# A change to a kernel

A Trainium2 kernel in Tile. Each change is traced through the code before it is run; then its result is given, and at the end why.

## The inputs

From the reference program:

~~~python
D_MODEL = 1024
BATCH = 1
SEQ = 1024
DEPTH = 1
HEAD_DIM = 64
CONV_CH = 256
CONV_WIDTH = 31
N_Q_HEADS = 12
N_KV_HEADS = 4
Q_PER_KV = N_Q_HEADS // N_KV_HEADS
NSA_WIDTH = N_Q_HEADS * HEAD_DIM
MIX_WIDTH = CONV_CH + NSA_WIDTH
KV_WIDTH = N_KV_HEADS * HEAD_DIM
CMP_LEN = 32
CMP_STRIDE = 16
CMP_HIDDEN = 256
SEL_BLOCK = 64
SEL_TOPK = 8
WINDOW = 512
Q_BLOCK = 64
N_BRANCH = 3
FORCED_BONUS = 1000.0
D_FF = -(-8 * D_MODEL // (3 * 256)) * 256
IN_COLS = 2 * CONV_CH + NSA_WIDTH + 6 * KV_WIDTH + N_BRANCH * N_Q_HEADS
EPS = 1e-6
kernel_name = "hymba_conformer_nsa_alibi_trunk"
_drawn_inputs = setup_inputs
def setup_inputs(seed: int = 0) -> dict:
    key = jax.random.key(seed)
    ks = jax.random.split(key, 20)
    f32 = jnp.float32
    def nrm(k, shape, scale):
        return jax.random.normal(k, shape, f32) * scale
    return {
        "x": nrm(ks[0], (BATCH, SEQ, D_MODEL), 1.0),
        "attn_norm": 1.0 + nrm(ks[1], (DEPTH, D_MODEL), 0.05),
        "w_in": nrm(ks[2], (DEPTH, D_MODEL, IN_COLS), D_MODEL ** -0.5),
        "conv_w": nrm(ks[3], (DEPTH, CONV_WIDTH, CONV_CH), CONV_WIDTH ** -0.5),
        "conv_b": nrm(ks[4], (DEPTH, CONV_CH), 0.01),
        "conv_ln_g": 1.0 + nrm(ks[5], (DEPTH, CONV_CH), 0.05),
        "conv_ln_b": nrm(ks[6], (DEPTH, CONV_CH), 0.01),
        "cmp_k_pe": nrm(ks[7], (DEPTH, CMP_LEN, HEAD_DIM), 0.1),
        "cmp_k_w1": nrm(ks[8], (DEPTH, CMP_LEN, HEAD_DIM, CMP_HIDDEN), (CMP_LEN * HEAD_DIM) ** -0.5),
        "cmp_k_w2": nrm(ks[9], (DEPTH, CMP_HIDDEN, HEAD_DIM), CMP_HIDDEN ** -0.5),
        "cmp_v_pe": nrm(ks[10], (DEPTH, CMP_LEN, HEAD_DIM), 0.1),
        "cmp_v_w1": nrm(ks[11], (DEPTH, CMP_LEN, HEAD_DIM, CMP_HIDDEN), (CMP_LEN * HEAD_DIM) ** -0.5),
        "cmp_v_w2": nrm(ks[12], (DEPTH, CMP_HIDDEN, HEAD_DIM), CMP_HIDDEN ** -0.5),
        "w_out": nrm(ks[13], (DEPTH, MIX_WIDTH, D_MODEL), MIX_WIDTH ** -0.5),
        "ffn_norm": 1.0 + nrm(ks[14], (DEPTH, D_MODEL), 0.05),
        "w_gate_up": nrm(ks[15], (DEPTH, D_MODEL, 2 * D_FF), D_MODEL ** -0.5),
        "w_down": nrm(ks[16], (DEPTH, D_FF, D_MODEL), D_FF ** -0.5),
        "final_norm": 1.0 + nrm(ks[17], (D_MODEL,), 0.05),
    }
def setup_inputs(seed=0):
    import zlib
    import numpy as np
    out = dict(_drawn_inputs(seed))
    spreads = {}
    factors = {'conv_b': 8.0,
     'conv_ln_g': 2.922,
     'conv_ln_b': 21.595,
     'cmp_k_pe': 38.743,
     'cmp_v_pe': 2.899}
    for name, (base, spread) in spreads.items():
        noise = np.random.default_rng([zlib.crc32(name.encode()), seed]).standard_normal(out[name].shape)
        drawn = base * np.exp(spread * noise) if base else spread * noise
        out[name] = jnp.asarray(drawn.astype(out[name].dtype))
    for name, factor in factors.items():
        out[name] = (out[name] * factor).astype(out[name].dtype)
    return out
~~~

## The kernel

This version passes the check below.

~~~python
import math
from contextlib import ExitStack
import numpy as np
import concourse.bass as bass
import concourse.tile as tile
from concourse import mybir
from concourse.masks import make_identity
from concourse._compat import with_exitstack
F32 = mybir.dt.float32
F32R = mybir.dt.float32r
AF = mybir.ActivationFunctionType
ALU = mybir.AluOpType
AX = mybir.AxisListType
PSUM = bass.MemoryType.PSUM
P = 128
T = 1024
DM = 1024
NT = T // P
KT = DM // P
CONV = 256
WIDTH = 31
HEADS = 12
GROUPS = 4
REP = HEADS // GROUPS
HD = 64
DFF = 2816
NF = DFF // P
EPS = 1e-6
SCALE = HD ** -0.5
BIG = 2.0 ** 96
BIG_C = 2.0 ** 104
CLAMP = 2.0 ** 90
FORCED = 1000.0
NEG = -1.0e30
C_Q = 2 * CONV
C_KC = C_Q + HEADS * HD
C_VC = C_KC + 256
C_KS = C_VC + 256
C_VS = C_KS + 256
C_KW = C_VS + 256
C_VW = C_KW + 256
C_G = C_VW + 256
WCH = 1096
def _slopes(n):
    def pow2(m):
        start = 2.0 ** (-8.0 / m)
        return [start ** (i + 1) for i in range(m)]
    c = 2 ** math.floor(math.log2(n))
    s = pow2(n) if c == n else pow2(c) + pow2(2 * c)[0::2][: n - c]
    return [float(v) for v in np.asarray(s, dtype=np.float32)]
SLOPES = _slopes(HEADS)
RATIO_B = 1.2
RATIO_C = 1.0
RATIO_D = 1.3
LEAD_D = -20.0
FIRST_B = 48
CMP_AT = (3, 6, 9, 12, 15, 18, 21, 24, 28, 32, 36, 40)
CMP_LAT = 3
CMP_PRE = 2
LEAD = 7.0
MIXLAT = 6.0
CMP_LAT2 = 2
@with_exitstack
def tile_hymba(ctx: ExitStack, tc, x, attn_norm, w_in, conv_w, conv_b, conv_ln_g, conv_ln_b,
               cmp_k_pe, cmp_k_w1, cmp_k_w2, cmp_v_pe, cmp_v_w1, cmp_v_w2,
               w_out, ffn_norm, w_gate_up, w_down, final_norm, out):
    nc = tc.nc
    dve, act, pool, pe, sp = nc.vector, nc.scalar, nc.gpsimd, nc.tensor, nc.sync
    def open_pool(name, side):
        stack = ExitStack()
        return stack, stack.enter_context(tc.tile_pool(name=name, bufs=1, side=side, reuse_waits="tile"))
    cp = ctx.enter_context(tc.tile_pool(name="const", bufs=1, side="left"))
    wp = ctx.enter_context(tc.tile_pool(name="weights", bufs=3, side="left"))
    ps = ctx.enter_context(tc.tile_pool(name="psum", bufs=4, space=PSUM))
    BANKS = {"s": 2, "t": 2, "o": 2, "z": 2}
    def bank(name, tag="z"):
        return ps.tile([P, 512], F32, tag=tag, name=name, bufs=BANKS[tag])
    q_d = tc.dram_tile([2, HEADS * HD, T], F32, name="q_d")
    ks_d = tc.dram_tile([2, 256, T], F32, name="ks_d")
    kw_d = tc.dram_tile([2, 256, T], F32, name="kw_d")
    vs_d = tc.dram_tile([T, GROUPS, P], F32, name="vs_d")
    vw_d = tc.dram_tile([T, GROUPS, P], F32, name="vw_d")
    mix_d = tc.dram_tile([2, DM, T], F32, name="mix_d")
    hot_d = tc.dram_tile([16, T], F32, name="hot_d")
    bias_d = tc.dram_tile([GROUPS, 16, 512], F32, name="bias_d")
    pc_d = tc.dram_tile([GROUPS, 4, P, 2 * REP * P], F32, name="pc_d")
    ident = cp.tile([P, P], F32, name="ident")
    make_identity(nc, ident)
    mhalf = cp.tile([P, 1], F32, name="mhalf")
    dve.memset(mhalf, -0.5)
    qsc = cp.tile([P, HEADS // 2], F32, name="qsc")
    for h in range(HEADS):
        pool.memset(qsc[(h % 2) * HD:(h % 2 + 1) * HD, h // 2:h // 2 + 1], -SCALE / SLOPES[h])
    gates = cp.tile([P, NT, 36], F32, name="gates")
    kc = cp.tile([P, GROUPS, 2, 64], F32R, name="kc")
    vcs = cp.tile([P, GROUPS, 2, HD], F32R, name="vcs")
    base = cp.tile([P, T + 640], F32, name="base")
    MM = 0.216
    def run(gen):
        for _ in gen:
            pass
    def weave(main, fill, ratio, lead=0.0):
        due = -lead
        for d in main:
            if d < 0:
                return
            due += d * ratio
            while due > 0:
                d2 = next(fill, None)
                if d2 is None:
                    break
                due -= d2
    class Feed:
        def __init__(self, loads, depth=3):
            self.loads, self.out, self.n, self.depth = loads, [], 0, depth
        def ahead(self, upto):
            while len(self.out) < min(upto, len(self.loads)):
                self.out.append(self.loads[len(self.out)]())
        def get(self, held=0):
            self.n += 1
            self.ahead(self.n - held + self.depth - 1)
            return self.out[self.n - 1]
    turn = [0, "z"]
    def acc_bank(name):
        turn[0] += 1
        return bank(name, turn[1][turn[0] % len(turn[1])])
    def load_w(parts, a, b, eng=pool):
        raw = wp.tile([P, WCH], F32, tag="raw", name="w_raw", bufs=2)
        hi = wp.tile([P, WCH], F32R, tag="whi", name="w_hi")
        lo = wp.tile([P, WCH], F32R, tag="wlo", name="w_lo")
        n = a * b
        v = raw[:, :n].rearrange("p (k c) -> p k c", k=a)
        for c, src in parts:
            sp.dma_start(v[:, :, c:c + src.shape[-1]], src.rearrange("(k p) c -> p k c", p=P))
        act.copy(hi[:, :n], raw[:, :n])
        eng.tensor_sub(lo[:, :n], raw[:, :n], hi[:, :n].bitcast(F32))
        return (hi[:, :n].rearrange("p (k c) -> p k c", k=a), lo[:, :n].rearrange("p (k c) -> p k c", k=a))
    def split(hi, lo, src):
        act.copy(hi, src)
        dve.tensor_sub(lo, src, hi.bitcast(F32))
    def norm_rows(dst, src, grow, p, tmp):
        ss = p.tile([P, 1], F32, tag="ss", name="ss", bufs=4)
        act.activation(tmp, src, AF.Square, accum_out=ss)
        rs = p.tile([P, 1], F32, tag="rs", name="rs", bufs=4)
        dve.tensor_scalar(rs, ss, 1.0 / DM, EPS, op0=ALU.mult, op1=ALU.add)
        pool.tensor_tensor(rs, rs, mhalf, op=ALU.pow)
        dve.scalar_tensor_tensor(dst, src, rs, grow, op0=ALU.mult, op1=ALU.mult)
    def transpose_tile(src, hhi, hlo, col, tag="t"):
        for jj in range(2):
            b = bank("tp", tag)
            for k in range(4):
                pe.transpose(b[:, k * P:(k + 1) * P], src[:, (jj * 4 + k) * P:(jj * 4 + k + 1) * P], ident)
            b3 = b.rearrange("p (k t) -> p k t", k=4)
            split(hhi[:, jj * 4:jj * 4 + 4, col:col + P], hlo[:, jj * 4:jj * 4 + 4, col:col + P], b3)
    pq_stack, pq = open_pool("pq", "right")
    p1_stack, p1 = open_pool("p1", "left")
    p2_stack, p2 = open_pool("p2", "left")
    pa_stack, pa = open_pool("pa", "right")
    def a4(name):
        return pa.tile([P, DM], F32, tag="a4", name=name, bufs=3)
    def t3(shape, dt, name, bufs=3):
        return pq.tile(shape, dt, tag=name, name=name, bufs=bufs)
    hhi = [p.tile([P, KT, 512], F32R, name=f"hhi{h}") for h, p in enumerate((pa, p1))]
    hlo = [p.tile([P, KT, 512], F32R, name=f"hlo{h}") for h, p in enumerate((pa, p1))]
    xts = []
    for t in range(NT):
        if t < 4:
            if t % 2 == 0:
                x2 = pa.tile([P, 2, DM], F32, tag="xc", name="xt", bufs=2)
            xts.append(x2[:, t % 2, :])
        elif t < 6:
            if t % 2 == 0:
                x2 = p2.tile([P, 2, DM], F32, tag="y", name="xt")
            xts.append(x2[:, t % 2, :])
        else:
            xts.append(p2.tile([P, DM], F32, tag="cacc", name="xt", bufs=2))
        sp.dma_start(xts[t], x[0, t * P:(t + 1) * P, :])
        if t == 0:
            grow = a4("grow")
            sp.dma_start(grow, attn_norm[0].partition_broadcast(P))
    for t in range(NT):
        xt = xts[t]
        xn = a4("xn")
        norm_rows(xn, xt, grow, pa, xn)
        transpose_tile(xn, hhi[t // 4], hlo[t // 4], (t % 4) * P)
    rows = a4("rows")[:, :P]
    dve.memset(rows, 0.0)
    sp.dma_start(rows[0:62, :], conv_w[0].rearrange("w (a c) -> (w a) c", a=2))
    sp.dma_start(rows[62:64, :], conv_b[0].rearrange("(a c) -> a c", a=2))
    sp.dma_start(rows[64:66, :], conv_ln_g[0].rearrange("(a c) -> a c", a=2))
    sp.dma_start(rows[66:68, :], conv_ln_b[0].rearrange("(a c) -> a c", a=2))
    sp.dma_start(rows[68:84, :], cmp_k_pe[0].rearrange("(j l) d -> j (l d)", l=2))
    sp.dma_start(rows[84:100, :], cmp_v_pe[0].rearrange("(j l) d -> j (l d)", l=2))
    rt = bank("rt", "t")
    pe.transpose(rt[:, :P], rows, ident)
    cols = p1.tile([P, P], F32, name="cols")
    dve.tensor_copy(cols, rt[:, :P])
    cb = pq.tile([P, NT, 64], F32, name="cb")
    pool.iota(cb, pattern=[[P, NT], [-16, 64]], base=0, channel_multiplier=1,
              allow_small_or_imprecise_dtypes=True)
    pool.tensor_scalar(cb, cb, -15.5, None, op0=ALU.add)
    pool.affine_select(cb, cb, pattern=[[P, NT], [-16, 64]], compare_op=ALU.is_ge, fill=BIG_C,
                       base=-31, channel_multiplier=1)
    ft = pq.tile([P, NT, 16], F32, name="ft")
    pool.memset(ft, FORCED)
    pool.affine_select(ft, ft, pattern=[[-P, NT], [64, 16]], compare_op=ALU.is_ge, fill=0.0,
                       base=127, channel_multiplier=-1)
    pool.memset(ft[:, :, 0:1], FORCED)
    pool.affine_select(ft, ft, pattern=[[P, NT], [-64, 16]], compare_op=ALU.is_ge, fill=NEG,
                       base=0, channel_multiplier=1)
    hot = a4("hot")
    pool.memset(hot[0:16, :], 1.0)
    pool.affine_select(hot[0:16, :], hot[0:16, :], pattern=[[1, T]], compare_op=ALU.is_ge, fill=0.0,
                       base=0, channel_multiplier=-64)
    pool.affine_select(hot[0:16, :], hot[0:16, :], pattern=[[-1, T]], compare_op=ALU.is_ge, fill=0.0,
                       base=63, channel_multiplier=64)
    sp.dma_start(hot_d, hot[0:16, :])
    pool.iota(base[:, :T], pattern=[[-1, T]], base=896, channel_multiplier=1,
              allow_small_or_imprecise_dtypes=True)
    pool.affine_select(base[:, :T], base[:, :T], pattern=[[-1, T]], compare_op=ALU.is_ge, fill=BIG,
                       base=896, channel_multiplier=1)
    pool.iota(base[:, T:T + P], pattern=[[-1, P]], base=512, channel_multiplier=1,
              allow_small_or_imprecise_dtypes=True)
    pool.affine_select(base[:, T:T + P], base[:, T:T + P], pattern=[[1, P]], compare_op=ALU.is_ge, fill=BIG,
                       base=-1, channel_multiplier=-1)
    pool.tensor_copy(base[:, T + P:], base[:, 512:T])
    def win_chunk(c0):
        return load_w([(0, w_in[0, :, c0:c0 + P])], KT, P)
    def gemm_t(o, wh, wl, hf):
        n = 0
        for k in range(KT):
            for a, b in ((wh, hhi), (wl, hhi), (wh, hlo)):
                pe.matmul(o, a[:, k, :], b[hf][:, k, :], start=n == 0, stop=n == 3 * KT - 1)
                n += 1
                yield MM
    def project_d(feed, dst, row, halves, scaled=False):
        wh, wl = feed.get()
        for hf in halves:
            o = acc_bank("zo")
            yield from gemm_t(o, wh, wl, hf)
            zh = p1.tile([P, 512], F32R, tag="zh", name="zh", bufs=2)
            zl = p1.tile([P, 512], F32R, tag="zl", name="zl", bufs=2)
            if scaled:
                sc = qsc[:, row // P:row // P + 1]
                act.mul(zh, o, sc)
                dve.scalar_tensor_tensor(zl, o, sc, zh.bitcast(F32), op0=ALU.mult, op1=ALU.subtract)
            else:
                split(zh, zl, o)
            for i, z in ((0, zh), (1, zl)):
                sp.dma_start(dst[i, row:row + P, hf * 512:(hf + 1) * 512], z.bitcast(F32))
    def compress_in(c0, pe_col):
        xh = pa.tile([P, 8, GROUPS, 68], F32R, tag="xc", name="xh", bufs=2)
        xl = pa.tile([P, 8, GROUPS, 68], F32R, tag="xc", name="xl", bufs=2)
        for X in (xh, xl):
            pool.memset(X[:, :, :, 64:68].bitcast(F32), 0.0)
        for s in range(2):
            split(xh[:, :, 0, 64 + s], xl[:, :, 0, 64 + s], cols[:, pe_col + 8 * s:pe_col + 8 * s + 8])
        ws = [win_chunk(c0 + m * P) for m in range(2)]
        for hf in range(2):
            for m in range(2):
                wh, wl = ws[m]
                o = acc_bank("zc")
                run(gemm_t(o, wh, wl, hf))
                for g2 in range(2):
                    for l2 in range(2):
                        src = o[g2 * 64:(g2 + 1) * 64, :].rearrange("p (c j l) -> p j c l", j=8, l=2)[:, :, :, l2]
                        sl = slice(l2 * 64, (l2 + 1) * 64)
                        dh = xh[sl, :, m * 2 + g2, hf * 32:hf * 32 + 32]
                        dl = xl[sl, :, m * 2 + g2, hf * 32:hf * 32 + 32]
                        split(dh, dl, src)
        return xh, xl
    def compress(xh, xl, w1, w2):
        w1f = w1[0].rearrange("l d h -> (l d) h")
        hs = [bank("h0"), bank("h1")]
        n = 0
        for jc in range(4):
            wh, wl = load_w([(0, w1f[jc * 512:(jc + 1) * 512, :])], 4, 256, dve)
            for j4 in range(4):
                j, s = (jc * 4 + j4) % 8, jc // 2
                for a, b in ((wh, xh), (wl, xh), (wh, xl)):
                    for ht in range(2):
                        pe.matmul(hs[ht][:, :264], a[:, j4, ht * P:(ht + 1) * P], b[:, j, :, s:s + 66],
                                  start=n < 2, stop=n >= 94)
                        n += 1
        ah = pa.tile([P, 2, 256], F32R, tag="ah", name="ah")
        al = pa.tile([P, 2, 256], F32R, tag="al", name="al")
        for ht in range(2):
            bc = pa.tile([P, 1], F32, tag="bc", name="bc", bufs=2)
            dve.tensor_copy(bc, hs[ht][:, 64:65])
            af = pa.tile([P, 256], F32, tag="af", name="af")
            act.activation(af.rearrange("p (g n) -> p g n", g=GROUPS),
                           hs[ht][:, :264].rearrange("p (g n) -> p g n", g=GROUPS)[:, :, 0:64],
                           AF.Silu, bias=bc)
            split(ah[:, ht, :], al[:, ht, :], af)
        w2r = pa.tile([P, 2, HD], F32, tag="w2r", name="w2r")
        sp.dma_start(w2r, w2[0].rearrange("(t p) d -> p t d", p=P))
        w2h = pa.tile([P, 2, P], F32R, tag="w2h", name="w2h")
        w2l = pa.tile([P, 2, P], F32R, tag="w2l", name="w2l")
        for c in range(2):
            split(w2h[:, :, c * HD:(c + 1) * HD], w2l[:, :, c * HD:(c + 1) * HD], w2r)
        return ah, al, w2h, w2l
    def compress_k(ah, al, w2h, w2l):
        o = bank("kc", "o")
        n = 0
        for ht in range(2):
            for a, b in ((w2h, ah), (w2l, ah), (w2h, al)):
                pe.matmul(o[:, :256], a[:, ht, :], b[:, ht, :], start=n == 0, stop=n == 5)
                n += 1
        split(kc[:, :, 0, :], kc[:, :, 1, :], o[:, :256].rearrange("p (g n) -> p g n", g=GROUPS))
    def compress_v(ah, al, w2h, w2l):
        o = bank("vc", "o")
        dup = pa.tile([P, 2, 2, GROUPS, 2, 64], F32R, tag="xc", name="dup", bufs=2)
        dh, dl = dup[:, 0], dup[:, 1]
        for c in range(2):
            for d, a in ((dh, ah), (dl, al)):
                dve.tensor_copy(d[:, :, :, c, :], a.bitcast(F32).rearrange("p t (g n) -> p t g n", g=GROUPS))
        for g in range(GROUPS):
            n = 0
            for ht in range(2):
                for a, b in ((dh, w2h), (dh, w2l), (dl, w2h)):
                    pe.matmul(o[:, g * HD:(g + 1) * HD], a[:, ht, g, :, :], b[:, ht, 0:HD],
                              start=n == 0, stop=n == 5)
                    n += 1
        o3 = o[:, :256].rearrange("p (g d) -> p g d", g=GROUPS)
        split(vcs[:, :, 0, :], vcs[:, :, 1, :], o3)
    def value_loads(c0, g0):
        return [lambda kh=kh: load_w([(0, w_in[0, kh * 512:(kh + 1) * 512, c0:c0 + 256]),
                                      (256, w_in[0, kh * 512:(kh + 1) * 512, C_G + g0:C_G + g0 + 18])], 4, 274)
                for kh in range(2)]
    def values(feed, g0, dst, hf):
        ws = [feed.get(), feed.get(1)]
        for t in range(hf * 4, hf * 4 + 4):
            o = acc_bank("vo")
            n = 0
            tt = slice((t % 4) * P, (t % 4 + 1) * P)
            for k in range(KT):
                wh, wl = ws[k // 4]
                for a, b in ((hhi, wh), (hhi, wl), (hlo, wh)):
                    pe.matmul(o[:, :274], a[hf][:, k, tt], b[:, k % 4, :], start=n == 0, stop=n == 3 * KT - 1)
                    n += 1
                    yield 0.117
            vv = p1.tile([P, GROUPS, 2, HD], F32R, tag="vv", name="vv", bufs=2)
            split(vv[:, :, 0, :], vv[:, :, 1, :], o[:, :256].rearrange("p (g d) -> p g d", g=GROUPS))
            gt = gates[:, t, g0:g0 + 18]
            act.activation(gt, o[:, 256:274], AF.Exp, scale=-1.0)
            dve.tensor_scalar(gt, gt, 1.0, None, op0=ALU.add)
            dve.reciprocal(gt, gt)
            sp.dma_start(dst[t * P:(t + 1) * P, :, :], vv.bitcast(F32).rearrange("p g s d -> p g (s d)"))
    def conv_in():
        y = p2.tile([P, 2, 30 + T], F32, tag="y", name="y")
        pool.memset(y[:, :, 0:30], 0.0)
        for ct in range(2):
            wvh, wvl = win_chunk(CONV + ct * P)
            wuh, wul = win_chunk(ct * P)
            for hf in range(2):
                ov, ou = acc_bank("cv"), acc_bank("cu")
                run(gemm_t(ov, wvh, wvl, hf))
                run(gemm_t(ou, wuh, wul, hf))
                sg = p1.tile([P, 512], F32, tag="zh", name="sg", bufs=2)
                act.activation(sg, ov, AF.Sigmoid)
                dve.tensor_mul(y[:, ct, 30 + hf * 512:30 + (hf + 1) * 512], ou, sg)
        return y
    def conv_tile(y, ct):
        ac = p2.tile([P, T], F32, tag="cacc", name="cacc", bufs=2)
        dve.tensor_scalar(ac, y[:, ct, 0:T], cols[:, ct:ct + 1], cols[:, 62 + ct:63 + ct], op0=ALU.mult, op1=ALU.add)
        for w in range(1, WIDTH):
            dve.scalar_tensor_tensor(ac, y[:, ct, w:w + T], cols[:, 2 * w + ct:2 * w + ct + 1], ac,
                                     op0=ALU.mult, op1=ALU.add)
        return ac
    def conv_norm(accs):
        for hf in range(2):
            ob = [bank("c0", "s"), bank("c1", "s")]
            for q4 in range(4):
                t = hf * 4 + q4
                b = bank("cl", "t")
                for ct in range(2):
                    pe.transpose(b[:, ct * P:(ct + 1) * P], accs[ct][:, t * P:(t + 1) * P], ident)
                st = p2.tile([P, 6], F32, tag="st", name="st", bufs=2)
                dve.bn_stats(st, b[:, :256])
                mv = p2.tile([P, 2], F32, tag="mv", name="mv", bufs=2)
                dve.bn_aggr(mv, st)
                rs = p2.tile([P, 1], F32, tag="crs", name="crs", bufs=4)
                dve.tensor_scalar(rs, mv[:, 1:2], EPS, None, op0=ALU.add)
                pool.tensor_tensor(rs, rs, mhalf, op=ALU.pow)
                cn = p2.tile([P, 256], F32, tag="cn", name="cn", bufs=2)
                dve.tensor_scalar(cn, b[:, :256], mv[:, 0:1], rs, op0=ALU.subtract, op1=ALU.mult)
                for ct in range(2):
                    pe.transpose(ob[ct][:, q4 * P:(q4 + 1) * P], cn[:, ct * P:(ct + 1) * P], ident)
            for ct in range(2):
                cf = p2.tile([P, 512], F32, tag="cf", name="cf")
                act.activation(cf, ob[ct], AF.Silu, scale=cols[:, 64 + ct:65 + ct], bias=cols[:, 66 + ct:67 + ct])
                zh = p1.tile([P, 512], F32R, tag="zh", name="mh", bufs=2)
                zl = p1.tile([P, 512], F32R, tag="zl", name="ml", bufs=2)
                split(zh, zl, cf)
                for i, z in ((0, zh), (1, zl)):
                    sp.dma_start(mix_d[i, ct * P:(ct + 1) * P, hf * 512:(hf + 1) * 512], z.bitcast(F32))
    def cmp_stage(g, qt):
        i0 = qt * 2
        qc = t3([P, REP, 256], F32R, "qc", 2)
        for w in range(2):
            sp.dma_start(qc[w * 64:(w + 1) * 64].bitcast(F32),
                         q_d[w, g * 192:(g + 1) * 192, i0 * P:(i0 + 2) * P].rearrange("(r d) t -> d r t", d=HD))
        s = t3([P, 6, 64], F32, "cs")
        s4 = s.rearrange("p (i r) n -> p i r n", r=REP)
        yield 0.0
        for il in range(2):
            sb = bank("sc", "s")
            for r in range(REP):
                pe.matmul(sb[:, r * P:(r + 1) * P], qc[:, r, il * P:(il + 1) * P], kc[:, g], start=True, stop=True)
            sb4 = sb[:, :384].rearrange("p (r c n) -> p r c n", r=REP, c=2)
            dve.tensor_tensor(s4[:, il], sb4[:, :, 0, :], cb[:, i0 + il, :].unsqueeze(1).to_broadcast([P, REP, 64]),
                              op=ALU.add)
            dve.tensor_tensor(s4[:, il], s4[:, il], sb4[:, :, 1, :], op=ALU.add)
        yield 0.7
        m = pq.tile([P, 6], F32, tag="cm", name="cm", bufs=3)
        dve.tensor_reduce(m, s, axis=AX.X, op=ALU.min)
        dve.tensor_scalar(m, m, CLAMP, None, op0=ALU.min)
        dve.tensor_tensor(s, s, m.unsqueeze(2).to_broadcast([P, 6, 64]), op=ALU.subtract)
        for r in range(REP):
            act.activation(s4[:, :, r, :], s4[:, :, r, :], AF.Exp, scale=-SLOPES[g * REP + r])
        l = pq.tile([P, 6], F32, tag="cl", name="cl", bufs=3)
        dve.tensor_reduce(l, s, axis=AX.X, op=ALU.add)
        dve.tensor_scalar(l, l, 1e-30, None, op0=ALU.max)
        dve.reciprocal(l, l)
        pool.tensor_tensor(s, s, l.unsqueeze(2).to_broadcast([P, 6, 64]), op=ALU.mult)
        pg = t3([P, 6, 64], F32, "pg")
        gt = gates[:, i0:i0 + 2, g * 9:(g + 1) * 9].rearrange("p i (r b) -> p i r b", b=3)[:, :, :, 0]
        pool.tensor_tensor(pg.rearrange("p (i r) n -> p i r n", r=REP), s4,
                           gt.unsqueeze(3).to_broadcast([P, 2, REP, 64]), op=ALU.mult)
        yield None
        pct = t3([P, 3, 2, P], F32R, "pct", 2)
        pt = bank("pt", "t")
        for v in range(3):
            pe.transpose(pt[:, v * P:(v + 1) * P], pg[:, 2 * v:2 * v + 2, :], ident)
        yield 0.33
        pt3 = pt[:, :384].rearrange("p (v q) -> p v q", q=P)
        for e in range(2):
            src = pt3[e * 64:(e + 1) * 64]
            act.copy(pct[0:64, :, e, :], src)
            dve.tensor_sub(pct[64:128, :, e, :], src, pct[0:64, :, e, :].bitcast(F32))
        sp.dma_start(pc_d[g, qt], pct.bitcast(F32).rearrange("p v e q -> p (v e q)"))
        done.add(("pc", g, qt))
        if qt < 2:
            return
        im = pq.tile([P, 2, 64], F32, tag="im", name="im", bufs=2)
        pool.tensor_tensor(im, s4[:, :, 0, :], s4[:, :, 1, :], op=ALU.add)
        pool.tensor_tensor(im, im, s4[:, :, 2, :], op=ALU.add)
        ib = pq.tile([P, 2, 16], F32, tag="ib", name="ib", bufs=2)
        im4 = im.rearrange("p i (j n) -> p i j n", n=4)
        dve.tensor_reduce(ib, im4, axis=AX.X, op=ALU.add)
        dve.tensor_tensor(ib[:, :, 1:16], ib[:, :, 1:16], im4[:, :, 0:15, 3], op=ALU.add)
        dve.tensor_tensor(ib, ib, ft[:, i0:i0 + 2, :], op=ALU.add)
        us = pq.tile([P, 2, 16], F32, tag="us", name="us", bufs=4)
        for il in range(2):
            mx = pq.tile([P, 8], F32, tag="mx", name="mx", bufs=2)
            dve.max(mx, ib[:, il, :])
            dve.match_replace(us[:, il, :], mx, ib[:, il, :], 4.0 * NEG)
        dve.tensor_tensor(us, us, ib, op=ALU.is_equal)
        chosen[g].append(us)
        if qt == 3:
            yield None
            ut = bank("ut", "t")
            for v in range(4):
                pe.transpose(ut[0:16, v * P:(v + 1) * P], chosen[g][v // 2][:, v % 2, :], ident)
            bt = pq.tile([16, 512], F32, tag="bt", name="bt")
            yield 0.43
            dve.tensor_scalar(bt, ut[0:16, :], BIG, None, op0=ALU.mult)
            sp.dma_start(bias_d[g], bt)
            done.add(("bias", g))
    chosen = [[] for _ in range(GROUPS)]
    done = set()
    def attention(p, bufs, extra, ratio):
        parts = ((0, 1), (2, 3), (4, 5, 6, 7))
        steps = [(part, g, i, br) for part in range(3) for g in range(GROUPS) for i in parts[part] for br in (1, 0)]
        kt, vt, q2s, pcts, prs, accs, both = {}, {}, {}, {}, {}, {}, {}
        def size(st):
            i = st[2]
            return i + 1 if st[3] == 0 else min(i + 1, 5)
        def load(st):
            part, g, i, br = st
            hf = i // 4
            ns = parts[part][-1] + 1
            if i == parts[part][0]:
                assert not hf or (("kv", g // 2) in done and ("v", g // 2) in done)
                src = (ks_d, kw_d)[br]
                kk = p.tile([P, 2, T], F32R, tag=f"k{br}", name="kt", bufs=bufs["k"])[:, :, :ns * P]
                kf = kk.bitcast(F32)
                sl = src[:, g * 64:(g + 1) * 64, :ns * P]
                sp.dma_start(kf[0:64, 0, :], sl[0])
                sp.dma_start(kf[64:128, 0, :], sl[0])
                sp.dma_start(kf[0:64, 1, :], sl[1])
                if br == 1:
                    sp.dma_start(kf[64:128, 1, :], sl[1])
                elif hf:
                    sp.dma_start(kf[64:80, 1, :], hot_d)
                kt[part, g, br] = kk
                vv = p.tile([P, NT, P], F32R, tag=f"v{br}", name="vt", bufs=bufs["v"])[:, :ns, :]
                sp.dma_start(vv.bitcast(F32), (vs_d, vw_d)[br][:ns * P, g, :].rearrange("(k p) d -> p k d", p=P))
                vt[part, g, br] = vv
            if br == 1:
                cols_i = slice(i * P, (i + 1) * P)
                q2 = p.tile([P, 2, REP, P], F32R, tag="q", name="q2", bufs=bufs["q"])
                qf = q2.bitcast(F32)
                qs = [q_d[w, g * 192:(g + 1) * 192, cols_i].rearrange("(r d) t -> d r t", d=HD) for w in range(2)]
                sp.dma_start(qf[0:64, 0], qs[0])
                sp.dma_start(qf[64:128, 0], qs[1])
                sp.dma_start(qf[0:64, 1], qs[0])
                if hf:
                    assert ("bias", g) in done
                    il = i - 4
                    for r in range(REP):
                        sp.dma_start(qf[64:80, 1, r, :], bias_d[g, :, il * P:(il + 1) * P])
                q2s[g, i] = q2
        def load_pct(st):
            part, g, i, br = st
            assert ("pc", g, i // 2) in done
            pct = p.tile([P, REP * P], F32R, tag="pct2", name="pct", bufs=2)
            sp.dma_start(pct.bitcast(F32), pc_d[g, i // 2, :, (i % 2) * REP * P:(i % 2 + 1) * REP * P])
            pcts[g, i] = pct
        def scores(st, r):
            part, g, i, br = st
            hf = i // 4
            kb = 80 if hf else 64
            if r == 0:
                load(st)
            nk = size(st)
            k0 = i + 1 - nk
            n = nk * P
            cut = {5: 384, 7: 384}.get(nk, 512)
            edges = [0, n] if n <= 512 else [0, cut, n]
            t0 = T - n if (br == 0 or nk < 5) else T
            if r == 0:
                prs[st] = [p.tile([P, REP], F32, tag="l3", name="l3", bufs=10)]
            l3 = prs[st][0]
            q2, kk_ = q2s[g, i], kt[part, g, br]
            if hf:
                pr = p.tile([P, T], F32, tag="pr", name="pr", bufs=bufs["pr"])
            else:
                if br == 1:
                    both[g, i, r] = p.tile([P, T], F32, tag="pr", name="pr", bufs=bufs["pr"])
                pr = both[g, i, r][:, (1 - br) * 512:(2 - br) * 512]
            m = 3.0e38
            dur = 0.0
            for a, e in zip(edges, edges[1:]):
                s = bank("s", "s")
                sv = s[:, :e - a]
                kk = slice(k0 * P + a, k0 * P + e)
                pe.matmul(sv, q2[:, 0, r, :], kk_[:, 0, kk], start=True, stop=False)
                if br == 0:
                    pe.matmul(sv, q2[0:kb, 1, r, :], kk_[0:kb, 1, kk], start=False, stop=True)
                else:
                    pe.matmul(sv, q2[:, 0, r, :], kk_[:, 1, kk], start=False, stop=True)
                dur += 2 * max(0.107, (e - a) / 2400.0)
                mn = p.tile([P, 1], F32, tag="m", name="m", bufs=16)
                dve.tensor_tensor_reduce(pr[:, a:e], sv, base[:, t0 + a:t0 + e], SLOPES[g * REP + r], m,
                                         ALU.add, ALU.min, mn)
                m = mn
            act.activation(pr[:, :n], pr[:, :n], AF.Exp, bias=m, scale=-1.0, accum_out=l3[:, r:r + 1])
            prs[st].append(pr)
            if r == REP - 1:
                cf = p.tile([P, REP], F32, tag="cf", name="cf", bufs=10)
                dve.tensor_scalar(l3, l3, 1e-30, None, op0=ALU.max)
                gv = gates[:, i, g * 9:(g + 1) * 9].rearrange("p (r b) -> p r b", b=3)[:, :, 1 + br]
                dve.reciprocal(l3, l3)
                dve.tensor_tensor(cf, gv, l3, op=ALU.mult)
                for r2 in range(REP):
                    x_ = prs[st][1 + r2][:, :n]
                    pool.tensor_tensor(x_, x_, cf[:, r2:r2 + 1].to_broadcast([P, n]), op=ALU.mult)
            return dur
        def transposed(st, kk):
            pt = bank("pt", "t")
            for r in range(REP):
                pe.transpose(pt[:, r * P:(r + 1) * P], prs[st][1 + r][:, kk * P:(kk + 1) * P], ident)
            ph = p.tile([P, REP * P], F32R, tag="ph", name="ph", bufs=bufs["ph"])
            pl = p.tile([P, REP * P], F32R, tag="pl", name="pl", bufs=bufs["ph"])
            split(ph, pl, pt[:, :384])
            return ph, pl
        def product(st, kk, ph, pl):
            part, g, i, br = st
            nk = size(st)
            dur = 0.32
            if br == 1 and kk == 0:
                accs[g, i] = bank("o", "o")
                pe.matmul(accs[g, i][:, :384], vcs[:, g], pcts[g, i], start=True, stop=False)
                dur += 0.16
            o = accs[g, i]
            v = vt[part, g, br][:, i + 1 - nk + kk, :]
            last = br == 0 and kk == nk - 1
            pe.matmul(o[:, :384], v, ph, start=False, stop=False)
            pe.matmul(o[:, :384], v, pl, start=False, stop=last)
            if last:
                ou = p.tile([P, 384], F32, tag="ou", name="ou")
                act.copy(ou[64:128, :], o[64:128, :384])
                dve.tensor_tensor(ou[0:64, :], o[0:64, :384], ou[64:128, :], op=ALU.add)
                oh = p.tile([P, 384], F32R, tag="oh", name="oh")
                act.copy(oh[0:64, :], ou[0:64, :])
                pool.tensor_sub(oh[64:128, :], ou[0:64, :], oh[0:64, :].bitcast(F32))
                r0 = CONV + g * 192
                done.add(("mix", g, i))
                for w in range(2):
                    sp.dma_start(mix_d[w, r0:r0 + 192, i * P:(i + 1) * P].rearrange("(r d) t -> d r t", d=HD),
                                 oh[w * 64:(w + 1) * 64, :].bitcast(F32).rearrange("d (r t) -> d r t", r=REP))
            return dur
        LAG = 2
        room = bufs["pr"] // REP
        def fits(n, want):
            used = sum(1 if st[2] >= 4 else 0.5 for st in steps[max(n, 0):want + 1])
            return math.ceil(used) <= room
        cost = [size(st) * 0.97 * (1 + ratio[st[0]]) for st in steps]
        asked = 0
        pend = []
        for n in range(-1, len(steps)):
            want, ahead = n + 2, 0.0
            while want < len(steps) and fits(n, want) and ahead < LEAD:
                ahead += cost[want - 1]
                want += 1
            want = min(want, len(steps))
            todo = [(st, r) for st in steps[asked:want] for r in range(REP)]
            asked = max(asked, want)
            if n < 0:
                load_pct(steps[0])
            elif steps[n][3] and n + 2 < len(steps):
                load_pct(steps[n + 2])
            ts = range(size(steps[n])) if n >= 0 else []
            m = max(len(ts), 1)
            total, given = len(todo), 0
            for k in range(m):
                if n >= 0:
                    ph, pl = transposed(steps[n], k)
                    yield 0.33
                    pend.append((steps[n], k, ph, pl))
                    if len(pend) > LAG:
                        yield product(*pend.pop(0))
                while given * m < total * (k + 1):
                    yield scores(*todo[given])
                    given += 1
            for fn in extra.get(n, ()):
                d = fn()
                if d:
                    yield d
        for a in pend:
            yield product(*a)
    xk = compress_in(C_KC, 68)
    y = conv_in()
    accs = [conv_tile(y, 0), conv_tile(y, 1)]
    compress_k(*compress(*xk, cmp_k_w1, cmp_k_w2))
    def q_load(m):
        return lambda: win_chunk(C_Q + m * P)
    def kv_loads():
        return [lambda c=c, m=m: win_chunk(c + m * P) for m in range(2) for c in (C_KW, C_KS)]
    def kv_project(feed, hf):
        for m in range(2):
            for dst in (kw_d, ks_d):
                yield from project_d(feed, dst, m * P, (hf,))
    feed = Feed([q_load(m) for m in range(6)])
    for m in range(6):
        run(project_d(feed, q_d, m * P, (0,), True))
    xv = compress_in(C_VC, 84)
    feed = Feed(value_loads(C_VS, 0) + value_loads(C_VW, 18))
    run(values(feed, 0, vs_d, 0))
    run(values(feed, 18, vw_d, 0))
    conv_norm(accs)
    for g in range(GROUPS):
        run(cmp_stage(g, 0))
    compress_v(*compress(*xv, cmp_v_w1, cmp_v_w2))
    run(kv_project(Feed(kv_loads()), 0))
    p2_stack.close()
    pa_stack.close()
    pc_stack, pc = open_pool("pc", "right")
    turn[1] = "z"
    def fill_b():
        f1 = Feed([q_load(0), q_load(1)] + value_loads(C_VS, 0) + [q_load(2)] + kv_loads()[:2] + value_loads(C_VW, 18)
                  + [q_load(m) for m in (3, 4, 5)] + kv_loads()[2:])
        for m in (0, 1):
            yield from project_d(f1, q_d, m * P, (1,), True)
        yield from values(f1, 0, vs_d, 1)
        done.add(("q", 0))
        yield from project_d(f1, q_d, 2 * P, (1,), True)
        done.add(("q", 1))
        for dst in (kw_d, ks_d):
            yield from project_d(f1, dst, 0, (1,))
        done.add(("kv", 0))
        yield from values(f1, 18, vw_d, 1)
        done.update({("v", 0), ("v", 1)})
        for m in (3, 4):
            yield from project_d(f1, q_d, m * P, (1,), True)
        done.add(("q", 2))
        yield from project_d(f1, q_d, 5 * P, (1,), True)
        done.add(("q", 3))
        for dst in (kw_d, ks_d):
            yield from project_d(f1, dst, P, (1,))
        done.add(("kv", 1))
    def ask(k, s):
        def go():
            while k and k not in done:
                next(fill)
            return next(s, None)
        return go
    def go_on(s):
        return lambda: next(s, None)
    def rest(s):
        def go():
            next(s, None)
            return sum(s, 0.0)
        return go
    stages = [(g, 1) for g in range(GROUPS)] + [(g, qt) for g in range(GROUPS) for qt in (2, 3)]
    extra = {}
    for (g, qt), at in zip(stages, CMP_AT):
        s = cmp_stage(g, qt)
        for dt, fn in ((-CMP_PRE, ask(("q", g) if qt > 1 else None, s)), (0, go_on(s)), (CMP_LAT, go_on(s)),
                       (CMP_LAT, go_on(s)), (CMP_LAT + CMP_LAT2, rest(s))):
            extra.setdefault(at + dt, []).append(fn)
    SETS = ((0, 1), (2, 3, 4, 5, 6, 7))
    x1s, h2, pools = {}, {}, {}
    def out_loads():
        return [lambda kq=kq, ch=ch, c=c: load_w(
            [(0, w_out[0, (kq * 4 + 2 * c) * P:(kq * 4 + 2 * c + 2) * P, ch * 512:(ch + 1) * 512])], 2, 512)
            for kq in range(2) for ch in range(2) for c in range(2)]
    def out_loads_k(p):
        def load(kt, ch):
            raw = p.tile([P, 512], F32, tag="oraw", name="o_raw")
            hi = p.tile([P, 512], F32R, tag="ohi", name="o_hi", bufs=2)
            lo = p.tile([P, 512], F32R, tag="olo", name="o_lo", bufs=2)
            sp.dma_start(raw, w_out[0, kt * P:(kt + 1) * P, ch * 512:(ch + 1) * 512])
            act.copy(hi, raw)
            pool.tensor_sub(lo, raw, hi.bitcast(F32))
            return hi, lo
        return [lambda kt=kq * 4 + k, ch=ch: load(kt, ch) for kq in range(2) for ch in range(2) for k in range(4)]
    def ffn_loads(fp):
        return ([lambda c=c: load_w([(0, w_gate_up[0, :, c:c + P])], KT, P)
                 for f in (2 * fp, 2 * fp + 1) for c in (f * P, DFF + f * P)]
                + [lambda f=f: load_w([(0, w_down[0, f * P:(f + 1) * P, :])], 1, DM) for f in (2 * fp, 2 * fp + 1)])
    def set_in(si, p):
        pools[si] = p
        nt = len(SETS[si])
        x1s[si] = [p.tile([P, DM], F32, name=f"x1_{t}") for t in SETS[si]]
        h2[si] = [p.tile([P, KT, nt * P], F32R, name=f"h2_{si}_{w}") for w in range(2)]
        for t, x1 in zip(SETS[si], x1s[si]):
            sp.dma_start(x1, x[0, t * P:(t + 1) * P, :])
    def mix_in(si, kq):
        assert all(("mix", g, i) in done for g in range(GROUPS) for i in SETS[si])
        t0, n = SETS[si][0] * P, len(SETS[si]) * P
        mix = [pools[si].tile([P, 4, n], F32R, tag="act", name="mix", bufs=2) for _ in range(2)]
        for w in range(2):
            sp.dma_start(mix[w].bitcast(F32),
                         mix_d[w, kq * 512:(kq + 1) * 512, t0:t0 + n].rearrange("(k p) t -> p k t", p=P))
        return mix
    def out_proj(feed, si, tags):
        for kq in range(2):
            mix = mix_in(si, kq)
            yield MIXLAT
            for ch in range(2):
                ws = [feed.get(), feed.get(1)]
                for t, x1 in enumerate(x1s[si]):
                    o = bank("wo", tags[t % len(tags)])
                    n = 0
                    for k in range(4):
                        wh, wl = ws[k // 2]
                        for a, b in ((0, wh), (0, wl), (1, wh)):
                            pe.matmul(o, mix[a][:, k, t * P:(t + 1) * P], b[:, k % 2, :], start=n == 0, stop=n == 11)
                            n += 1
                            yield MM
                    xs = x1[:, ch * 512:(ch + 1) * 512]
                    dve.tensor_tensor(xs, o, xs, op=ALU.add)
    def out_proj_k(feed, si, tags):
        for kq in range(2):
            mix = mix_in(si, kq)
            feed.ahead(feed.n + 2)
            yield 0.0 if kq == 0 else MIXLAT
            for ch in range(2):
                os = [bank("wo", tags[t % len(tags)]) for t in range(len(x1s[si]))]
                for k in range(4):
                    wh, wl = feed.get()
                    for t, o in enumerate(os):
                        for n, (a, b) in enumerate(((0, wh), (0, wl), (1, wh))):
                            pe.matmul(o, mix[a][:, k, t * P:(t + 1) * P], b, start=k == 0 and n == 0,
                                      stop=k == 3 and n == 2)
                            yield MM
                for o, x1 in zip(os, x1s[si]):
                    xs = x1[:, ch * 512:(ch + 1) * 512]
                    dve.tensor_tensor(xs, o, xs, op=ALU.add)
    def load_row(vec, p):
        g = p.tile([P, DM], F32, tag="grow", name="grow")
        sp.dma_start(g, vec.partition_broadcast(P))
        return g
    def ffn_norm_in(si, tag):
        p = pools[si]
        grow = load_row(ffn_norm[0], p)
        for t, x1 in enumerate(x1s[si]):
            xn = p.tile([P, DM], F32, tag="a4", name="xn")
            norm_rows(xn, x1, grow, p, xn)
            yield 4.0
            transpose_tile(xn, h2[si][0], h2[si][1], t * P, tag)
            yield 0.9
    def norm_out(si, ts, grow, p):
        for t in ts:
            xn = pools[si].tile([P, DM], F32, tag="a4", name="xo")
            norm_rows(xn, x1s[si][t], grow, p, xn)
            tt = SETS[si][t]
            sp.dma_start(out[0, tt * P:(tt + 1) * P, :], xn)
    def ffn(feed, fp, si, tags, after=None):
        p = pools[si]
        nt = len(SETS[si])
        n_all = nt * P
        aw = p.tile([P, 2, 2, n_all], F32R, tag="act", name="aw", bufs=2)
        nb = 0
        chunks = [(c, min(c + 512, n_all)) for c in range(0, n_all, 512)]
        for f2 in range(2):
            gu = [[], []]
            if n_all == 256:
                o2 = bank("gu", tags[nb % len(tags)])
                nb += 1
                gu = [[o2[:, 0:256]], [o2[:, 256:512]]]
            for s in range(2):
                wh, wl = feed.get()
                if n_all > 256:
                    for c in chunks:
                        gu[s].append(bank("gu", tags[nb % len(tags)])[:, :c[1] - c[0]])
                        nb += 1
                for (a, e), o in zip(chunks, gu[s]):
                    n = 0
                    for k in range(KT):
                        for w, h in ((wh, 0), (wl, 0), (wh, 1)):
                            pe.matmul(o, w[:, k, :], h2[si][h][:, k, a:e], start=n == 0, stop=n == 3 * KT - 1)
                            n += 1
                            yield (e - a) / 2380.0
            for (a, e), g_, u_ in zip(chunks, gu[0], gu[1]):
                af = p.tile([P, min(512, n_all)], F32, tag="af", name="af", bufs=2)[:, :e - a]
                act.activation(af, g_, AF.Silu)
                dve.tensor_tensor(af, u_, af, op=ALU.mult)
                split(aw[:, 0, f2, a:e], aw[:, 1, f2, a:e], af)
        yield 3.0
        wd = [feed.get(), feed.get(1)]
        for t in range(nt):
            for ch in range(2):
                o = bank("dn", tags[nb % len(tags)])
                nb += 1
                n = 0
                for k in range(2):
                    wh, wl = wd[k]
                    for a, b in ((0, wh), (0, wl), (1, wh)):
                        pe.matmul(o, aw[:, a, k, t * P:(t + 1) * P], b[:, 0, ch * 512:(ch + 1) * 512],
                                  start=n == 0, stop=n == 5)
                        n += 1
                        yield MM
                xs = x1s[si][t][:, ch * 512:(ch + 1) * 512]
                dve.tensor_tensor(xs, o, xs, op=ALU.add)
            if after:
                after(t)
    def ffn_all():
        return [ld for fp in range(NF // 2) for ld in ffn_loads(fp)]
    p3 = {}
    def fill_all():
        yield from fill_b()
        p1_stack.close()
        p3["stack"], p = open_pool("p3", "left")
        feed = Feed(out_loads() + ffn_all())
        set_in(0, p)
        yield MIXLAT
        yield from out_proj(feed, 0, "z")
        yield from ffn_norm_in(0, "z")
        for fp in range(NF // 2):
            yield from ffn(feed, fp, 0, "z")
        grow = load_row(final_norm, p)
        norm_out(0, range(len(SETS[0])), grow, p)
    def second(feed, p):
        set_in(1, p)
        yield from out_proj_k(Feed(out_loads_k(p), 2), 1, "sotsot")
        yield from ffn_norm_in(1, "t")
    BUFS = dict(k=1, v=1, q=3, pr=9, ph=3)
    fill = fill_all()
    with tc.manual_schedule(engines={mybir.EngineType.PE}):
        for _ in range(FIRST_B):
            next(fill)
        weave(attention(pc, BUFS, extra, (RATIO_B, RATIO_B, RATIO_C)), fill, RATIO_C)
        pc_stack.close()
        pq_stack.close()
        pd_stack, pd = open_pool("pd", "right")
        weave(second(None, pd), fill, RATIO_D, LEAD_D)
        run(fill)
    feed = Feed(ffn_all())
    tags = "zsotzsot"
    for fp in range(NF // 2 - 1):
        run(ffn(feed, fp, 1, tags))
    grow = load_row(final_norm, pd)
    run(ffn(feed, NF // 2 - 1, 1, tags, lambda t: norm_out(1, (t,), grow, pd)))
    pd_stack.close()
    p3["stack"].close()
_INS = ['x', 'attn_norm', 'w_in', 'conv_w', 'conv_b', 'conv_ln_g', 'conv_ln_b',
        'cmp_k_pe', 'cmp_k_w1', 'cmp_k_w2', 'cmp_v_pe', 'cmp_v_w1', 'cmp_v_w2',
        'w_out', 'ffn_norm', 'w_gate_up', 'w_down', 'final_norm']
_OUTS = [((1, 1024, 1024), 'float32')]
def kernel(**inputs):
    import numpy as _np
    import concourse.bacc as _bacc
    import concourse.tile as _tile
    from concourse import mybir as _mybir
    from concourse.bass_utils import run_bass_kernel_spmd as _run
    nc = _bacc.Bacc("TRN2", target_bir_lowering=False, num_devices=1)
    arrays, args = {}, []
    for name in _INS:
        a = _np.ascontiguousarray(inputs[name])
        arrays[f"in_{name}_dram"] = a
        args.append(nc.dram_tensor(f"in_{name}_dram", a.shape, _mybir.dt.from_np(a.dtype), kind="ExternalInput").ap())
    for i, (shape, dtype) in enumerate(_OUTS):
        dt = _mybir.dt.from_np(_np.dtype(dtype))
        args.append(nc.dram_tensor(f"out_{i}_dram", shape, dt, kind="ExternalOutput").ap())
    with _tile.TileContext(nc, schedule_with_timeline_sim=True) as tc:
        tile_hymba(tc, *args)
    r = _run(nc, [arrays], core_ids=[0])
    got = tuple(r.results[0][f"out_{i}_dram"] for i in range(len(_OUTS)))
    return got[0]
~~~

## The check

Each version is built for the chip and then run in the instruction-level simulator with its race detector on. The run must end, and the outputs must be finite and agree with the reference within bounds. A version can fail by a data race, a semaphore race, a deadlock, NaN or inf, wrong values, a read of memory that it has not written, or a refusal by the build. The simulator fills memory that was never written with NaN and refuses most reads of bytes that still belong to an earlier tile. Tile gives a tile its slot at its first write; tiles of one tag take their slots in the order in which the code first writes them, while other ready work may be reordered; a deadlock over slots is found when the kernel is built. The race detector takes semaphore waits and drains, with what follows from them, as order. Queue order serves between TensorE's matmuls and transposes, except in the row-tile case below; on another engine it does not order a compute instruction's write after an earlier compute instruction's read, whatever the distance. It also counts as data races, when nothing orders them, two engines on one PSUM bank and 32-partition quadrant, reads included; two matmuls from different row tiles of one tiling mode into one bank and quadrant; and two Pool instructions in which different Q7 cores both read or both write the same 16 partitions, the cores being counted from each operand's start partition. A wait on an engine's compute instruction covers its earlier compute instructions. Most reads of SBUF or PSUM bytes last written under another tensor's name are refused, padding included.

## Change 1, to the kernel above

~~~diff
--- before.py
+++ after.py
@@ -72,7 +72,7 @@
     cp = ctx.enter_context(tc.tile_pool(name="const", bufs=1, side="left"))
     wp = ctx.enter_context(tc.tile_pool(name="weights", bufs=3, side="left"))
     ps = ctx.enter_context(tc.tile_pool(name="psum", bufs=4, space=PSUM))
-    BANKS = {"s": 2, "t": 2, "o": 2, "z": 2}
+    BANKS = {"s": 2, "t": 3, "o": 1, "z": 2}
     def bank(name, tag="z"):
         return ps.tile([P, 512], F32, tag=tag, name=name, bufs=BANKS[tag])
     q_d = tc.dram_tile([2, HEADS * HD, T], F32, name="q_d")
~~~

### Trace

1. There is one hunk. `BANKS` goes from `{"s": 2, "t": 2, "o": 2, "z": 2}` to `{"s": 2, "t": 3, "o": 1, "z": 2}`. It alters the PSUM slot counts of tags "t" and "o" wherever `bank(name, tag)` is called. No shape, index or instruction changes.

2. Space: each tile is `[P, 512]` F32, or 2048 bytes per partition, which is one bank. The sum is 2+3+1+2 = 8 banks, and the Trainium skill's PSUM page gives 8 banks of 2 KiB per partition. The allocation fits exactly, as before.

3. Tag "t" with three slots. Users are `transpose_tile`, the top-level `rt`, `conv_norm`, `cmp_stage`, `transposed` and the later stages. A third slot only lets a writer start earlier, in a bank of its own. Each tile still has its own bank, and Tile orders reuse through releases. Nothing here can be starved by more slots.

4. Tag "o" in the compression code. `compress_k` takes `bank("kc", "o")`, six matmuls, then `split` reads it. `compress_v` takes `bank("vc", "o")`, fills four 64-column groups, then `split`. Each holds one "o" tile at a time, and the `kc` reads depend only on matmuls already issued. One slot is enough.

5. Tag "o" in `attention`. `product` takes `accs[g, i] = bank("o", "o")` at `br == 1 and kk == 0`, and the last product has `br == 0 and kk == nk - 1`. Steps are ordered `for g ... for i ... for br in (1, 0)`, and `pend` is popped first in, first out. For (g=0, i=0), the products are br 1 kk 0, then br 0 kk 0, which is last; `act.copy(ou[64:128, :], ...)` and `dve.tensor_tensor(ou[0:64, :], ...)` then read the bank. The next tile, (0, 1), is first written after that. Does the new tile's matmul wait on anything behind itself on PE? The two readers need only PE work already issued, so the wait ends. The same holds for i = 7, with 5+8 products. It costs a stall and no cycle.

6. Tag "o" in `out_proj_k`. `second` calls `out_proj_k(Feed(out_loads_k(p), 2), 1, "sotsot")`. `SETS[1]` is (2..7), so `x1s[1]` has six entries. The line `os = [bank("wo", tags[t % len(tags)]) for t in range(len(x1s[si]))]` gives tags s, o, t, s, o, t for t = 0..5. That is two "s", two "o" (t = 1 and t = 4) and two "t". The pool now has 2, 1 and 3 slots.

7. Are both "o" tiles alive together? The loop is `for k in range(4)` outside and `for t, o in enumerate(os)` inside. Trip k=0: t=0 writes s, t=1 writes o with `start=k == 0 and n == 0` and thereby takes the only slot, t=2 writes t, t=3 writes s, and t=4 makes its first write to the second "o" tile. That write needs a slot. The slot is freed only after t=1's last accessor, `dve.tensor_tensor(xs, o, xs, op=ALU.add)`, which follows t=1's k=3 matmul having `stop=k == 3 and n == 2`.

8. Can t=1's k=1..3 matmuls run before t=4's k=0? `weave(second(None, pd), fill, RATIO_D, LEAD_D)` sits inside `with tc.manual_schedule(engines={mybir.EngineType.PE})`, so PE keeps the written order: t=4 at k=0 comes before t=1 at k=1. The wait is circular.

9. Would a freer PE order help? Weights `ohi` and `olo` have `bufs=2`. The k=2 weights need the k=0 slot released, and k=0's weights are read by t=4's k=0 matmuls, which are themselves waiting. The t=1 chain needs k=2 and k=3 weights. The cycle closes this way too, so it does not rest on the manual order alone.

10. Remaining uses. `ffn` with "zsotzsot" for 768 columns takes z, s for gate and o, t for up, so one "o" per `f2`; `dn` tiles are evacuated one by one. These would be satisfiable, as would the fill, which uses "z" only.

11. Forecast: the second "o" tile in the first `ch` pass of `out_proj_k` can never get a slot while the first is still accumulating. This is certain on every schedule and is met as a slot deadlock while the kernel is built, before any value or race could show.

Verdict before the run: it deadlocks (chance of passing: 2 in 100).

### Result

The version deadlocked.

~~~text
DeadlockException: Deadlock detected!
Tile mix_11607 (needed by I-11609, InstDMACopy from kernel.py::745) is waiting for a slot of tag 'act' of pool 'pd' (bufs=2); all of that tag's slots are held by mix_11009, mix_11010.
Tile grow_15486 (needed by I-15487, InstDMACopy from kernel.py::784) is waiting for a slot of tag 'grow' (without tag= or offset=, a tile's tag is its name) of pool 'pd' (bufs=1); all of that tag's slots are held by grow_11821.
Tile o_raw_11395 (needed by I-11398, InstDMACopy from kernel.py::724) is waiting for a slot of tag 'oraw' of pool 'pd' (bufs=1); all of that tag's slots are held by o_raw_11315.
Tile o_hi_11316 (needed by I-11319, InstTensorCopy from kernel.py::725) is waiting for a slot of tag 'ohi' of pool 'pd' (bufs=2); all of that tag's slots are held by o_hi_11014, o_hi_11020.
Tile wo_11230 (needed by I-11282, InstMatmult from kernel.py::776) is waiting for a slot of tag 'o' of pool 'psum' (bufs=1); all of that tag's slots are held by wo_11227.
Tile w_hi_11306 (needed by I-11309, InstTensorCopy from kernel.py::135) is waiting for a slot of tag 'whi' of pool 'weights' (bufs=3); all of that tag's slots are held by w_hi_11211, w_hi_11217, w_hi_11261.
Tile w_raw_11951 (needed by I-11954, InstDMACopy from kernel.py::134) is waiting for a slot of tag 'raw' of pool 'weights' (bufs=2); all of that tag's slots are held by w_raw_11305, w_raw_11351.
If the tiles on a line above must be live at the same time, raise bufs= for their tag or give some of them another tag.
  line 908, in kernel: with _tile.TileContext(nc, schedule_with_timeline_sim=True) as tc:
~~~

## Trying a fix

Steps 6 to 8 found this fault: `wo_11227`, holding the only slot of tag 'o' (bufs=1), is the t=1 tile, and `wo_11230`, needed by I-11282, is t=4. A repair must fit six live tiles into s=2, t=3, o=1, so t=4 takes the added "t" bank.

~~~diff
--- before.py
+++ after.py
@@ -866,5 +866,5 @@
     def second(feed, p):
         set_in(1, p)
-        yield from out_proj_k(Feed(out_loads_k(p), 2), 1, "sotsot")
+        yield from out_proj_k(Feed(out_loads_k(p), 2), 1, "sotstt")
         yield from ffn_norm_in(1, "t")
     BUFS = dict(k=1, v=1, q=3, pr=9, ph=3)
~~~

The six accumulators now ask for two "s", one "o" and three "t", exactly the slots in `BANKS`, and the fill woven beside them uses only "z". The next `ch` pass waits only for copies of finished sums. `ffn_norm_in(1, "t")` starts after those sums. PSUM stays at eight banks. The remaining risk is a later slot wait in `ffn`, whose "o" tiles are each evacuated without later PE work; it looks small. Chance of passing: 93 in 100.

The patched version passed the check.

The run bears out the slot count: the patched version passed the check, though it was not run on a chip. The patch cures the fault and keeps both new counts. What it gives up is a spare "t" bank during `out_proj_k`. "must fit six live tiles" is too strong, since summing fewer tiles at once would also do. "waits only for copies" is false: the sums leave by `op=ALU.add`, and weights are awaited too. Of `ffn_norm_in(1, "t")`, the transposes come after those sums, but the load of its row need not: in the message `grow_11821` already holds its slot.

## Why change 1 failed

The deciding rule, from the loop order in `out_proj_k` and the deadlock message, is that tiles of one tag that must be live together may not outnumber its slots. Before the change, "sotsot" asked for two tiles of each of three tags, and `BANKS` gave each of them two slots. That match protected the call.

On a chip. The build stops while the instructions are being ordered, so no program exists and nothing reaches a chip.

The trace in hindsight. Step 7 decided it, with step 6's count of two "o" tiles, and step 8 closed the circle through the manual PE order. The message also fits step 9's second closure: tag 'ohi' has both of its slots held. The pass of the patched version, which keeps one "o" slot, bears out that the tag's other uses can be satisfied.

To carry over. When slot counts move between PSUM tags, count for every tag how many of its tiles must be live at once, above all where the contraction loop stands outside the tile loop, and compare with the new counts, not just the eight-bank total.
